# A change to a kernel

A Trainium2 kernel in raw Bass. Each change is traced through the code before it is run; then its result is given, and at the end why.

## The inputs

From the reference program:

~~~python
D_MODEL = 1024
BATCH = 1
SEQ = 512
DEPTH = 1
N_META = 16
CHUNK = 128
PAD_FRONT = CHUNK - N_META
D_MIX = D_MODEL
RET_HEADS = 4
RET_DK = D_MIX // 2 // RET_HEADS
RET_DV = D_MIX // 2 // RET_HEADS
MLSTM_HEADS = 4
MLSTM_DH = D_MIX // 2 // MLSTM_HEADS
CONV_K = 5
N_EXPERTS = 16
EC_CAPACITY = 2
D_FF = 128 * ((8 * D_MODEL // 3 + 127) // 128)
ROPE_BASE = 10000.0
EPS = 1e-6
NEG = -1e30
RET_QK = RET_HEADS * RET_DK
RET_V = RET_HEADS * RET_DV
ML_W = MLSTM_HEADS * MLSTM_DH
N_GATES = 4 * MLSTM_HEADS
PROJ_SIZES = (RET_QK, RET_QK, RET_V, RET_V, ML_W, ML_W, ML_W, ML_W, N_GATES)
PROJ_COLS = sum(PROJ_SIZES)
SPLIT_AT = tuple(int(s) for s in np.cumsum(PROJ_SIZES)[:-1])
N_MEM = 256
SSD_D_INNER = D_MODEL
SSD_HEAD_DIM = 64
SSD_HEADS = SSD_D_INNER // SSD_HEAD_DIM
SSD_GROUPS = 4
SSD_HEADS_PER_GROUP = SSD_HEADS // SSD_GROUPS
SSD_STATE = 128
SSD_CONV = 4
SSD_CHUNK = 128
SSD_CONV_DIM = SSD_D_INNER + 2 * SSD_GROUPS * SSD_STATE
DIL_HEADS_PER_GROUP = 4
def setup_inputs(seed=0):
    out = dict(first_inputs(seed))
    for name, value in second_inputs(seed + 1).items():
        if name != "x":
            out[name + "_2"] = value
    return out
def setup_inputs(seed=0):
    import zlib
    import numpy as np
    out = dict(_drawn_inputs(seed))
    spreads = {}
    factors = {'conv_b': 3.337,
     'dil_q_norm_w_2': 6.268,
     'dil_k_norm_w_2': 6.015,
     'mem_norm_w_2': 5.351,
     'mem_q_norm_w_2': 7.268,
     'mem_k_norm_w_2': 5.875,
     'ssd_conv_b_2': 8.0,
     'ssd_d_2': 8.0,
     'ssd_norm_w_2': 5.457,
     'norm_ffn_w_2': 3.942}
    for name, (base, spread) in spreads.items():
        noise = np.random.default_rng([zlib.crc32(name.encode()), seed]).standard_normal(out[name].shape)
        drawn = base * np.exp(spread * noise) if base else spread * noise
        out[name] = jnp.asarray(drawn.astype(out[name].dtype))
    for name, factor in factors.items():
        out[name] = (out[name] * factor).astype(out[name].dtype)
    return out
~~~

## The kernel

This version passes the check below. Parts that the changes do not touch are left out, as marked.

~~~python
from contextlib import ExitStack, contextmanager
import concourse.bass as bass
from concourse import mybir
ALU = mybir.AluOpType
ACT = mybir.ActivationFunctionType
F32 = mybir.dt.float32
I32 = mybir.dt.int32
U32 = mybir.dt.uint32
F32R = mybir.dt.float32r
AX_X = mybir.AxisListType.X
P = 128
D = 1024
KD = D // P
SEQ = 512
META = 16
TOK = SEQ + META
# ... lines 17 to 19 left out
NT = SEQ // P
# ... lines 21 to 49 left out
    def ps(self, name, shape, dt=F32):
        return self.stack.enter_context(self.nc.psum_tensor(f"{self.name}_{name}", shape, dt))
# ... lines 52 to 55 left out
    before = nc.snapshot_sems()
# ... lines 57 to 79 left out
def normalise(nc, name, x, tiles, gain_col, ident, xT, gain_row=None, kept=None):
    n_tiles = len(tiles)
    split = isinstance(xT, tuple)
    with Stage(nc, name) as st:
# ... lines 84 to 98 left out
        def part(buf, n):
# ... lines 100 to 104 left out
        with nc.Block() as block:
            @block.scalar
            def _(act):
# ... lines 108 to 115 left out
                for n in range(n_tiles if split else 0):
# ... lines 117 to 120 left out
                    act.copy(part(xT[0], n), to_split(n)).then_inc(high_done, 1)
            @block.vector
            def _(dve):
# ... lines 124 to 126 left out
                order(dve.tensor_scalar(ssq[:, :], ssq[:, :], 1.0 / D, EPS, ALU.mult, ALU.add))
# ... lines 128 to 139 left out
                def evacuate(n):
# ... lines 141 to 143 left out
                    if split:
# ... lines 145 to 147 left out
                        dve.tensor_tensor(part(xT[1], n), to_split(n), part(xT[0], n).bitcast(F32),
                                          ALU.subtract).then_inc(evac_done, 1)
                    elif kept is None:
                        dve.tensor_tensor(part(xT, n), turned_of(n), gain, ALU.mult).then_inc(evac_done, 1)
                    else:
                        dve.tensor_copy(part(xT, n), turned_of(n)).then_inc(evac_done, 1)
# ... lines 154 to 174 left out
        self.col, self.rows, self.parts, self.tokens, self.after = col, rows, parts, tokens, after
# ... lines 176 to 179 left out
def added_chunks(w, source, x, tiles):
    return [(w[:, :, n * 256:(n + 1) * 256], source, token_jobs(
        tiles, 256, lambda nc, i, r, ps, n=n: nc.vector.tensor_tensor(
            x[:r, i, n * 256:(n + 1) * 256], x[:r, i, n * 256:(n + 1) * 256], ps, ALU.add), "dve"))
# ... lines 184 to 277 left out
    def __init__(self, nc, st, name, chunks, banks=3, wide=256, k_max=KD):
        self.nc, self.chunks, self.banks = nc, chunks, banks
        self.jobs = [(c, job) for c, (_, _, js) in enumerate(chunks) for job in js]
        self.first, self.last = {}, {}
# ... lines 282 to 429 left out
def split_of(st, name, shape, side="left"):
# ... lines 431 to 445 left out
def head_norm(dve, order, act_sem, dve_sem, y, tiles, stats, moments, inv):
# ... lines 447 to 451 left out
    order(dve.tensor_scalar(inv[:, :], moments[:, :, 1], EPS, None, ALU.add))
# ... lines 453 to 460 left out
def retention(nc, io, rqk, rv, rg, y):
    scale = float(P) ** -0.5
    n_t = len(ALL_TILES)
    with Stage(nc, "ret") as st:
# ... lines 465 to 481 left out
        mixed = st.ps("mixed", [P, 4, 512])
        landed, rot_half, rotated, abs_done, soft_done, arg_done = (
            st.sem(s) for s in ("landed", "rot_half", "rotated", "abs_done", "soft_done", "arg_done"))
        exp_done, decay_ready, scored, weighted_ready, mix_done, mix_out = (
            st.sem(s) for s in ("exp_done", "decay_ready", "scored", "weighted_ready", "mix_done", "mix_out"))
        var_ready, root_ready, dve_order, act_order = (
            st.sem(s) for s in ("var_ready", "root_ready", "dve_order", "act_order"))
        with nc.Block() as block:
# ... lines 490 to 498 left out
            def _(act):
# ... lines 500 to 508 left out
                for h in range(HEADS):
                    act.wait_ge(arg_done, h + 1)
                    act.activation(arg[:, :], arg[:, :], ACT.Exp).then_inc(exp_done, 1)
                    for n, (i, rows, _) in enumerate(ALL_TILES):
                        m = h * n_t + n
                        act.wait_ge(mix_done, m + 1)
                        act.copy(y[:rows, i, h * P:(h + 1) * P], mixed[:rows, m % 4, 0:P]).then_inc(mix_out, 1)
# ... lines 516 to 518 left out
            def _(dve):
# ... lines 520 to 522 left out
                for g in range(2):
# ... lines 524 to 528 left out
                    dve.tensor_tensor(x, x, swapped[:, :, :], ALU.add).then_inc(rotated, 1)
# ... lines 530 to 533 left out
                for h in range(HEADS):
                    order(dve.tensor_scalar(arg[:, :], ahead[:, :], lg[:, h:h + 1], None, ALU.mult))
                    dve.scalar_tensor_tensor(arg[:, :], behind[:, :], lg[:, HEADS + h:HEADS + h + 1], arg[:, :],
                                             ALU.mult, ALU.add).then_inc(arg_done, 1)
# ... lines 538 to 542 left out
                    for n, (_, rows, col) in enumerate(ALL_TILES):
                        m = h * n_t + n
                        dve.wait_ge(scored, m + 1)
                        if h >= 2:
                            dve.wait_ge(mix_done, n_t * (h - 1))
# ... lines 548 to 553 left out
                dve.wait_ge(mix_out, n_t * HEADS)
# ... lines 555 to 559 left out
            def _(pe):
                pe.wait_ge(rotated, 2)
                for h in range(HEADS):
# ... lines 563 to 572 left out
                    for n, (_, rows, col) in enumerate(ALL_TILES):
                        m = h * n_t + n
                        if m >= 4:
                            pe.wait_ge(mix_out, m - 3)
                        for s, (si, srows, _) in enumerate(ALL_TILES):
                            last = pe.matmul(mixed[:rows, m % 4, 0:P], weighted[:srows, h % 2, s, col:col + rows],
                                             rv[:srows, si, h * P:(h + 1) * P],
                                             start=(s == 0), stop=(s == n_t - 1))
                        last.then_inc(mix_done, 1)
def mlstm_gates(nc, io, cols, gates, ident, g_col, exp_col, max_rows, scratch):
    with Stage(nc, "mlg") as st:
# ... lines 584 to 594 left out
        with nc.Block() as block:
            @block.vector
            def _(dve):
                order = InOrder(dve, dve_order)
                order(dve.memset(ones[:, :], 1.0))
                for g in range(4):
                    order(dve.tensor_scalar(gates[:, g, :], gates[:, g, :], cols[:HEADS, first + g:first + g + 1],
                                            None, ALU.add))
# ... lines 603 to 607 left out
                for d in range(2):
                    def way(ap):
                        return ap if d == 0 else ap[:, ::-1]
                    order(dve.tensor_tensor_scan(way(run[:, d, :]), ones[:, :], way(lf[:, d, :]), 0.0,
                                                 ALU.mult, ALU.add))
# ... lines 613 to 615 left out
                    order(dve.tensor_tensor(rows4[:, 2 + d, :], run[:, d, :], top[:, d, :], ALU.add))
# ... lines 617 to 648 left out
def conv_silu(nc, name, padded, n_tiles, taps, tokens, weight, bias, out):
    with Stage(nc, name) as st:
        acc = st.sb("acc", [P, 2, tokens])
        conv_done, silu_done, dve_order = st.sem("conv_done"), st.sem("silu_done"), st.sem("dve_order")
        with nc.Block() as block:
            @block.vector
            def _(dve):
                order = InOrder(dve, dve_order)
                for c in range(n_tiles):
# ... lines 658 to 660 left out
                    order(dve.tensor_scalar(a, padded[:, c, 0:tokens], weight(c, 0), bias(c), ALU.mult, ALU.add))
                    for j in range(1, taps):
                        ins = dve.scalar_tensor_tensor(a, padded[:, c, j:j + tokens], weight(c, j), a,
                                                       ALU.mult, ALU.add)
# ... lines 665 to 682 left out
def mlstm(nc, io, qk, v1, mo, y, g_col, exp_col, max_rows):
# ... lines 684 to 687 left out
    with Stage(nc, "mls") as st:
        raw = st.sb("raw", [P, n_t, TOK])
        arg = st.sb("arg", [P, 3, TOK])
        weight = st.sb("weight", [P, 2, n_t, TOK])
# ... lines 692 to 698 left out
        mixed = st.ps("mixed", [P, 4, 512])
        landed, scored, raw_ready, arg_ready, exp_ready, weight_ready, mix_done, mix_out = (
            st.sem(s) for s in ("landed", "scored", "raw_ready", "arg_ready", "exp_ready", "weight_ready",
                                "mix_done", "mix_out"))
# ... lines 703 to 706 left out
        with nc.Block() as block:
# ... lines 708 to 733 left out
            def _(dve):
# ... lines 735 to 747 left out
                def weigh(p, n):
# ... lines 749 to 753 left out
                    if p >= 2:
                        dve.wait_ge(mix_done, n_t * (p - 1))
                    if n == 0:
                        dve.wait_ge(raw_ready, n_t * (h + 1))
                    order(dve.tensor_tensor(weight[:rows, p % 2, n, lo:hi], arg[:rows, m % 3, lo:hi],
                                            raw[:rows, n, lo:hi], ALU.mult))
                    dve.tensor_tensor(weight[:rows, p % 2, n, col:col + rows],
                                      weight[:rows, p % 2, n, col:col + rows], keep[:rows, d, 0:rows],
                                      ALU.mult).then_inc(weight_ready, 1)
                def take_out(p):
                    h, d = passes[p]
                    for n, (i, rows, _) in enumerate(order_of):
                        m = p * n_t + n
                        dve.wait_ge(mix_done, m + 1)
                        ps = mixed[:rows, m % 4, :]
# ... lines 769 to 776 left out
                        else:
                            ins = dve.scalar_tensor_tensor(out, ps[:, 0:P], c, out, ALU.mult, ALU.add)
                        ins.then_inc(mix_out, 1)
                        dve.wait_ge(mix_out, m + 1)
# ... lines 781 to 796 left out
            def _(pe):
# ... lines 798 to 807 left out
                def mix(p):
                    h, d = passes[p]
                    pe.wait_ge(weight_ready, n_t * (p + 1))
                    for n, (_, rows, col) in enumerate(order_of):
                        m = p * n_t + n
                        if m >= 4:
                            pe.wait_ge(mix_out, m - 3)
                        keys = range(0, n + 1) if d == 0 else range(n, n_t)
                        for s in keys:
                            si, srows, _ = order_of[s]
                            last = pe.matmul(mixed[:rows, m % 4, 0:P + 1],
                                             weight[:srows, p % 2, s, col:col + rows], v1[:srows, si, h, :],
                                             start=(s == keys[0]), stop=(s == keys[-1]))
                        last.then_inc(mix_done, 1)
# ... lines 822 to 827 left out
def turn_rows(nc, name, x, tiles, ident, xT, k_tiles=KD):
    split = isinstance(xT, tuple)
    with Stage(nc, name) as st:
# ... lines 831 to 834 left out
        def part(buf, n):
            _, rows, col = tiles[n]
            return buf[:, :, col:col + rows]
        with nc.Block() as block:
# ... lines 839 to 848 left out
            def _(act):
                for n in range(len(tiles) if split else 0):
                    act.wait_ge(turn_done, n + 1)
                    act.copy(part(xT[0], n), turned_of(n)).then_inc(high_done, 1)
            @block.vector
            def _(dve):
                for n in range(len(tiles)):
                    if split:
                        dve.wait_ge(high_done, n + 1)
                        dve.tensor_tensor(part(xT[1], n), turned_of(n), part(xT[0], n).bitcast(F32),
                                          ALU.subtract).then_inc(taken, 1)
                    else:
                        dve.wait_ge(turn_done, n + 1)
                        dve.tensor_copy(part(xT, n), turned_of(n)).then_inc(taken, 1)
def route(nc, io, h, h_dram, u, u_dram, uT, ident, slot_gate, slot_tok):
    n_t = len(ALL_TILES)
    with Stage(nc, "route") as st:
# ... lines 866 to 879 left out
        with nc.Block() as block:
# ... lines 881 to 909 left out
            def _(dve):
# ... lines 911 to 920 left out
                order(dve.tensor_reduce(total[:, :], logits[:, :, :], AX_X, ALU.add))
# ... lines 922 to 950 left out
def expert_ffn(nc, io, u_dram, slot_gate, slot_tok, ident, h_dram):
# ... lines 952 to 970 left out
    with Stage(nc, "ffn") as st:
# ... lines 972 to 1018 left out
        with nc.Block() as block:
# ... lines 1020 to 1032 left out
            def _(pool):
# ... lines 1034 to 1041 left out
                def store(e):
# ... lines 1043 to 1046 left out
                    pool.indirect_dma_start(h_dram, bass.IndirectOffsetOnAxis(ap=y_rows[:, 0:1], axis=0),
                                            result[:, :], None, compute_op=ALU.add).then_inc(y_added, 16)
# ... lines 1049 to 1299 left out
SSD_HEADS = 16
SSD_HD = D // SSD_HEADS
SSD_GROUPS = 4
SSD_RATIO = SSD_HEADS // SSD_GROUPS
# ... lines 1304 to 1317 left out
OFF_DQ = OFF_DT + SSD_HEADS
# ... lines 1319 to 1331 left out
def rms_groups(nc, name, xs, groups, width, gain, feed=None):
    n = len(xs)
    with Stage(nc, name) as st:
# ... lines 1335 to 1340 left out
        with nc.Block() as block:
# ... lines 1342 to 1354 left out
            def _(dve):
                order = InOrder(dve, dve_order)
                for i in range(n):
                    dve.wait_ge(squared, i + 1)
                    dve.tensor_reduce(ssq[:, i, :], grouped(squares[:, i % 2, :]), AX_X, ALU.add
                                      ).then_inc(summed, 1)
                dve.wait_ge(summed, n)
                order(dve.tensor_scalar(ssq[:, :, :], ssq[:, :, :], 1.0 / width, EPS, ALU.mult, ALU.add))
# ... lines 1363 to 1383 left out
def ssd_prepare(nc, io, cols, dt_raw, xbc, ident, acum_col, xs, x_dt, scratch, x_stored, feed):
    with Stage(nc, "ssp") as st:
        dt = st.sb("dt", [SSD_HEADS, SEQ])
        soft = st.sb("soft", [SSD_HEADS, SEQ])
        acum = st.sb("acum", [SSD_HEADS, SEQ])
        ones = st.sb("ones", [SSD_HEADS, SEQ])
        a = st.sb("a", [SSD_HEADS, 1])
        dt_col = st.sb("dt_col", [P, NT, SSD_HEADS])
        small = st.ps("small", [P, NT, 2, SSD_HEADS])
        turned = st.ps("turned", [P, 2, D])
        abs_done, soft_done, a_done, rows_done, cols_turned, x_turned, x_out, stored, dve_order, act_order = (
            st.sem(s) for s in ("abs_done", "soft_done", "a_done", "rows_done", "cols_turned", "x_turned", "x_out",
                                "stored", "dve_order", "act_order"))
        bias, a_log = COLS_2["dt_bias"][0], COLS_2["a_log"][0]
        with nc.Block() as block:
            @block.vector
            def _(dve):
                order = InOrder(dve, dve_order)
                order(dve.memset(ones[:, :], 1.0))
                order(dve.tensor_scalar(dt_raw[:, :], dt_raw[:, :], cols[:SSD_HEADS, bias:bias + 1], None, ALU.add))
                dve.scalar_tensor_tensor(soft[:, :], dt_raw[:, :], -1.0, dt_raw[:, :], ALU.mult,
                                         ALU.max).then_inc(abs_done, 1)
                dve.wait_ge(soft_done, 1)
                order(dve.scalar_tensor_tensor(dt[:, :], dt_raw[:, :], 0.0, soft[:, :], ALU.max, ALU.add))
                dve.wait_ge(a_done, 1)
                order(dve.tensor_scalar(soft[:, :], dt[:, :], a[:, :], -1.0, ALU.mult, ALU.mult))
                dve.tensor_tensor_scan(acum[:, :], ones[:, :], soft[:, :], 0.0, ALU.mult, ALU.add
                                       ).then_inc(rows_done, 1)
                dve.wait_ge(cols_turned, 1)
                order(dve.tensor_copy(acum_col[:, :, :], small[:, :, 0, :]))
                order(dve.tensor_copy(dt_col[:, :, :], small[:, :, 1, :]))
                dve.wait_ge(x_stored, 16)
                for i in range(NT):
                    dve.wait_ge(x_turned, i + 1)
                    order(dve.tensor_copy(xs[:, i, :], turned[:, i % 2, :]))
                    dve.sem_inc(x_out, 1)
                    order(dve.tensor_tensor(
                        x_dt[:, i, :].rearrange("p (h e) -> p h e", h=SSD_HEADS),
                        xs[:, i, :].rearrange("p (h e) -> p h e", h=SSD_HEADS),
                        dt_col[:, i, :].unsqueeze(2).broadcast_to([P, SSD_HEADS, SSD_HD]), ALU.mult))
                    feed.dve(dve, i, NT)
            @block.scalar
            def _(act):
                order = InOrder(act, act_order)
                act.activation(a[:, :], cols[:SSD_HEADS, a_log:a_log + 1], ACT.Exp).then_inc(a_done, 1)
                act.wait_ge(abs_done, 1)
                order(act.activation(soft[:, :], soft[:, :], ACT.Exp, scale=-1.0))
                act.activation(soft[:, :], soft[:, :], ACT.Ln, bias=1.0).then_inc(soft_done, 1)
                feed.act(act)
            @block.gpsimd
            def _(pool):
                feed.pool(pool)
            @block.tensor
            def _(pe):
                def turn_x(i):
                    if i >= 2:
                        pe.wait_ge(x_out, i - 1)
                    for k in range(KD):
                        last = pe.transpose(turned[:, i % 2, k * P:(k + 1) * P], xbc[:, k, i * P:(i + 1) * P],
                                            ident[:, :])
                    last.then_inc(x_turned, 1)
                turn_x(0)
                turn_x(1)
                feed.pe(pe, 0, 4)
                feed.pe(pe, 1, 4)
                pe.wait_ge(rows_done, 1)
                for i in range(NT):
                    pe.transpose(small[:, i, 0, :], acum[:, i * P:(i + 1) * P], ident[:SSD_HEADS, :SSD_HEADS])
                    last = pe.transpose(small[:, i, 1, :], dt[:, i * P:(i + 1) * P], ident[:SSD_HEADS, :SSD_HEADS])
                last.then_inc(cols_turned, 1)
                feed.pe(pe, 2, 4)
                turn_x(2)
                feed.pe(pe, 3, 4)
                turn_x(3)
            @block.sync
            def _(sp):
                feed.sp(sp, 0, 2)
                sp.wait_ge(rows_done, 1)
                sp.dma_start(scratch, acum[:, :]).then_inc(stored, 16)
                feed.sp(sp, 1, 2)
                sp.wait_ge(stored, 16)
def ssd(nc, io, xbc, acum_dram, acum_col, x_dt, z, y, feed, z_end):
    ring = 2 * SSD_RATIO
    with Stage(nc, "ssd") as st:
        raw = st.sb("raw", [P, NT, SEQ])
        arg = st.sb("arg", [P, 3, SEQ])
        weight = st.sb("weight", [P, 2, NT, SEQ])
# ... lines 1471 to 1477 stand in the diff
        rows_in = [st.sem("rows_in0"), st.sem("rows_in1")]
        with nc.Block() as block:
            @block.sync
            def _(sp):
                def rows_of(group):
                    if group >= 2:
                        sp.wait_ge(arg_ready, NT * SSD_RATIO * (group - 1))
                    for hd in range(group * SSD_RATIO, (group + 1) * SSD_RATIO):
                        sp.dma_start(xbc[:, hd % ring, :], acum_dram[hd:hd + 1, :].partition_broadcast(P)
                                     ).then_inc(rows_in[group % 2], 16)
                rows_of(0)
                sp.dma_start(keep[:, :, :], io["c_keep"]).then_inc(landed, 16)
                sp.dma_start(skip[:, :], io["ssd_d_row"].partition_broadcast(P)).then_inc(landed, 16)
                rows_of(1)
                for p in range(SSD_HEADS):
                    feed.sp(sp, p, SSD_HEADS)
                    if p in (SSD_RATIO, 2 * SSD_RATIO):
                        rows_of(p // SSD_RATIO + 1)
                sp.wait_ge(landed, 32)
            @block.gpsimd
            def _(pool):
                feed.pool(pool)
            @block.scalar
            def _(act):
                for p in range(SSD_HEADS):
                    g = p // SSD_RATIO
                    if p % SSD_RATIO == 0:
                        if p:
                            act.wait_ge(weight_ready, NT * p)
                        for n in range(NT):
                            act.wait_ge(scored, g * NT + n + 1)
                            act.copy(raw[:, n, n * P:], scores[:, (g * NT + n) % 2, n * P:]).then_inc(raw_ready, 1)
                    for n in range(NT):
                        m = p * NT + n
                        act.wait_ge(arg_ready, m + 1)
                        act.activation(arg[:, m % 3, n * P:], arg[:, m % 3, n * P:], ACT.Exp
                                       ).then_inc(exp_ready, 1)
                    feed.act(act, p, SSD_HEADS)
            @block.vector
            def _(dve):
                order = InOrder(dve, dve_order)
                dve.wait_ge(landed, 32)
                def exponents(p, n):
                    m = p * NT + n
                    if m >= 3:
                        dve.wait_ge(weight_ready, m - 2)
                    if n == 0 and p % SSD_RATIO == 0:
                        group = p // SSD_RATIO
                        dve.wait_ge(rows_in[group % 2], 16 * SSD_RATIO * (group // 2 + 1))
                    dve.tensor_scalar(arg[:, m % 3, n * P:], xbc[:, p % ring, n * P:], acum_col[:, n, p:p + 1], 0.0,
                                      ALU.subtract, ALU.min).then_inc(arg_ready, 1)
                def weigh(p, n):
                    m = p * NT + n
                    dve.wait_ge(exp_ready, m + 1)
                    if p >= 2:
                        dve.wait_ge(mix_done, NT * (p - 1))
                    dve.tensor_tensor(weight[:, p % 2, n, n * P:], arg[:, m % 3, n * P:], raw[:, n, n * P:],
                                      ALU.mult).then_inc(weight_ready, 1)
                def take_out(p):
                    part = slice(p * SSD_HD, (p + 1) * SSD_HD)
                    for i in range(NT):
# ... lines 1539 to 1545 stand in the diff
                    if p % SSD_RATIO == 0:
                        dve.wait_ge(raw_ready, NT * (p // SSD_RATIO + 1))
                        for n in range(NT):
                            order(dve.tensor_tensor(raw[:, n, n * P:(n + 1) * P], raw[:, n, n * P:(n + 1) * P],
                                                    keep[:, 0, :], ALU.mult))
                    for n in range(NT):
                        if n + 2 < NT:
                            exponents(p, n + 2)
                        weigh(p, n)
                    if p:
                        take_out(p - 1)
                    feed.dve(dve, p, SSD_HEADS)
                take_out(SSD_HEADS - 1)
                dve.wait_ge(mix_out, NT * SSD_HEADS)
                feed.wait_for(dve, z_end - 1)
                for i in range(NT):
                    order(dve.tensor_tensor(y[:, i, :], y[:, i, :], z[:, i, :], ALU.mult))
            @block.tensor
            def _(pe):
                def score(g):
                    for n in range(NT):
                        m = g * NT + n
                        if m >= 2:
                            pe.wait_ge(raw_ready, m - 1)
                        pe.matmul(scores[:, m % 2, n * P:], xbc[:, KD + g, n * P:(n + 1) * P],
                                  xbc[:, KD + SSD_GROUPS + g, n * P:SEQ], start=True, stop=True
                                  ).then_inc(scored, 1)
                def mix(p):
# ... lines 1574 to 1583 stand in the diff
                for p in range(SSD_HEADS):
                    feed.pe(pe, p, SSD_HEADS)
                    if p % SSD_RATIO == SSD_RATIO - 1 and p + 1 < SSD_HEADS:
                        score(p // SSD_RATIO + 1)
                    mix(p)
def rope(nc, io, qk):
    heads = 2 * DIL_HEADS
    two_pi = (6.28125, 0.00193500518798828125, 3.0199159819567e-07)
    magic = 1.5 * 2.0 ** 23
    pi = 3.1415925
    with Stage(nc, "rope") as st:
        pos_i = st.sb("pos_i", [P, NT], I32)
        pos = st.sb("pos", [P, NT])
        inv = st.sb("inv", [P, ROT_HALF])
        ang = st.sb("ang", [P, NT, ROT_HALF])
        turns = st.sb("turns", [P, 2, NT, ROT_HALF])
        rest = st.sb("rest", [P, 2, NT, ROT_HALF])
        a, b, c, d = (st.sb(s, [P, heads, ROT_HALF]) for s in "abcd")
        landed, reduced, sines, dve_order = (st.sem(s) for s in ("landed", "reduced", "sines", "dve_order"))
        with nc.Block() as block:
            @block.sync
            def _(sp):
                sp.dma_start(pos_i[:, :], io["positions"]).then_inc(landed, 16)
                sp.dma_start(inv[:, :], io["c_inv"].partition_broadcast(P)).then_inc(landed, 16)
                sp.wait_ge(landed, 32)
            @block.vector
            def _(dve):
                order = InOrder(dve, dve_order)
                dve.wait_ge(landed, 32)
                order(dve.tensor_copy(pos[:, :], pos_i[:, :]))
                order(dve.tensor_tensor(ang[:, :, :], pos[:, :].unsqueeze(2).broadcast_to([P, NT, ROT_HALF]),
                                        inv[:, :].unsqueeze(1).broadcast_to([P, NT, ROT_HALF]), ALU.mult))
                for w in range(2):
                    t, r = turns[:, w, :, :], rest[:, w, :, :]
                    order(dve.tensor_scalar(t, ang[:, :, :], 0.15915494309189535, 0.25 * w, ALU.mult, ALU.add))
                    order(dve.tensor_scalar(t, t, magic, None, ALU.add))
                    order(dve.tensor_scalar(t, t, magic, None, ALU.subtract))
                    order(dve.scalar_tensor_tensor(r, t, -two_pi[0], ang[:, :, :], ALU.mult, ALU.add))
                    order(dve.scalar_tensor_tensor(r, t, -two_pi[1], r, ALU.mult, ALU.add))
                    order(dve.scalar_tensor_tensor(r, t, -two_pi[2], r, ALU.mult, ALU.add))
                    if w:
                        order(dve.tensor_scalar(r, r, 1.5707963267948966, None, ALU.add))
                    order(dve.tensor_scalar(r, r, pi, -pi, ALU.min, ALU.max))
                dve.sem_inc(reduced, 1)
                dve.wait_ge(sines, 1)
                for i in range(NT):
                    x1, x2 = qk[:, i, :, 0:ROT_HALF], qk[:, i, :, ROT_HALF:ROT]
                    sin = rest[:, 0, i, :].unsqueeze(1).broadcast_to([P, heads, ROT_HALF])
                    cos = rest[:, 1, i, :].unsqueeze(1).broadcast_to([P, heads, ROT_HALF])
                    order(dve.tensor_tensor(a[:, :, :], x1, cos, ALU.mult))
                    order(dve.tensor_tensor(b[:, :, :], x2, sin, ALU.mult))
                    order(dve.tensor_tensor(c[:, :, :], x2, cos, ALU.mult))
                    order(dve.tensor_tensor(d[:, :, :], x1, sin, ALU.mult))
                    order(dve.tensor_tensor(x1, a[:, :, :], b[:, :, :], ALU.subtract))
                    order(dve.tensor_tensor(x2, c[:, :, :], d[:, :, :], ALU.add))
            @block.scalar
            def _(act):
                act.wait_ge(reduced, 1)
                act.activation(rest[:, :, :, :], rest[:, :, :, :], ACT.Sin).then_inc(sines, 1)
def attend(nc, name, units, ident, groups, wide, scale):
    n_u = len(units)
    with Stage(nc, name) as st:
        s = st.sb("s", [P, 2, groups, wide])
        pT = st.sb("pT", [P, 2, groups, wide])
        peak = st.sb("peak", [P, 2])
        total = st.sb("total", [P, 2])
        scores = st.ps("scores", [P, groups, 512])
        turned = st.ps("turned", [P, groups, 512])
        mixed = st.ps("mixed", [P, 2, 512])
        scored, masked, peaked, exped, turn_done, turn_out, mix_done, mix_out, dve_order = (
            st.sem(x) for x in ("scored", "masked", "peaked", "exped", "turn_done", "turn_out", "mix_done",
                                "mix_out", "dve_order"))
        with nc.Block() as block:
            @block.tensor
            def _(pe):
                def score(u):
                    pieces, w, _, _, _ = units[u]
                    if u:
                        pe.wait_ge(masked, u)
                    for g in range(groups):
# ... lines 1664 to 1676 left out
                def mix(u):
                    _, w, _, values, out = units[u]
                    pe.wait_ge(turn_out, u + 1)
                    if u >= 2:
                        pe.wait_ge(mix_out, u - 1)
                    blocks = [(g, n) for g in range(groups) for n in range(w // P)]
                    for g, n in blocks:
                        last = pe.matmul(mixed[:, u % 2, 0:out.shape[1]], pT[:, u % 2, g, n * P:(n + 1) * P],
                                         values(g, n), start=((g, n) == blocks[0]), stop=((g, n) == blocks[-1]))
                    last.then_inc(mix_done, 1)
# ... lines 1687 to 1694 left out
            def _(dve):
                order = InOrder(dve, dve_order)
                for u in range(n_u + 2):
                    if u < n_u:
# ... lines 1699 to 1705 left out
                        else:
                            order(dve.scalar_tensor_tensor(now, scores[:, :, 0:w], scale, mask, ALU.mult, ALU.add))
# ... lines 1708 to 1711 left out
                    if u >= 2:
                        v, out = u - 2, units[u - 2][4]
                        dve.wait_ge(mix_done, v + 1)
                        order(dve.reciprocal(total[:, v % 2:v % 2 + 1], total[:, v % 2:v % 2 + 1]))
                        order(dve.tensor_scalar(out, mixed[:, v % 2, 0:out.shape[1]], total[:, v % 2:v % 2 + 1],
                                                None, ALU.mult))
                        dve.sem_inc(mix_out, 1)
            @block.scalar
            def _(act):
                for u in range(n_u + 1):
                    if u < n_u:
                        w = units[u][1]
                        act.wait_ge(peaked, u + 1)
                        if u >= 2:
                            act.wait_ge(mix_out, u - 1)
# ... lines 1727 to 1729 left out
                    if u >= 1:
                        v, w = u - 1, units[u - 1][1]
                        act.wait_ge(turn_done, v + 1)
                        if v >= 2:
                            act.wait_ge(mix_done, v - 1)
# ... lines 1735 to 1775 left out
G_TOK = 4
G_GROUPS = DTOK // G_TOK
G_BATCH = 16
# ... lines 1779 to 1794 left out
    last = SEL_PIECES - 1
# ... lines 1796 to 1799 left out
    before = {"dot": ("finish", 0), "coef": ("dot", PEER_SLOTS - 1), "acc": ("coef", 0)}
# ... lines 1801 to 1836 left out
class Selection:
    def __init__(self, nc, io, st, sc, cand):
# ... lines 1839 to 1846 left out
        self.part = st.sb("part", [P, 2, H, T], U32)
# ... lines 1848 to 1876 left out
    def piece(self, i, n, turned):
        H, T, order, dve = PEER_HEADS, PEER_TOP, self.order, self.dve
        part, partf, picked, top, cand = self.part, self.partf, self.picked, self.top, self.cand
# ... lines 1880 to 1886 left out
        elif n == 10:
            order(dve.tensor_copy(self.ixf[:, :, :], self.ix[:, :, :]))
            v4 = self.v[:, :, :].rearrange("p (h c) t -> p h c t", c=2)
            order(dve.tensor_tensor(cand[:, :, :, :], v4[:, :, 0, :].unsqueeze(3).broadcast_to([P, H, T, T]),
                                    v4[:, :, 1, :].unsqueeze(2).broadcast_to([P, H, T, T]), ALU.add))
# ... lines 1892 to 1894 left out
        elif n == 16:
            order(dve.tensor_scalar(part[:, 0, :, :], self.pos[:, :, :], 4, None, ALU.logical_shift_right))
            order(dve.tensor_scalar(part[:, 1, :, :], self.pos[:, :, :], T - 1, None, ALU.bitwise_and))
            order(dve.tensor_copy(partf[:, :, :, :], part[:, :, :, :]))
# ... lines 1899 to 1902 left out
        elif n < 23:
# ... lines 1904 to 1914 left out
            else:
                order(dve.tensor_reduce(picked[:, c, :, :], match, AX_X, ALU.add))
        else:
            if i == 0:
                for a, b in ((0, 1), (1, 0)):
                    order(dve.scalar_tensor_tensor(
                        self.row_f[:, a, :].rearrange("p (h t) -> p h t", h=H), picked[:, a, :, :], float(PEER_KEYS),
                        picked[:, b, :, :], ALU.mult, ALU.add))
# ... lines 1923 to 1927 left out
    def finish(self, i, turned):
# ... lines 1929 to 1934 left out
        order(dve.tensor_reduce(self.total[:, :], t, AX_X, ALU.add))
# ... lines 1936 to 1939 left out
def peer_experts(nc, io, hn, hnT, h, ident, score_dram, a_dram, g_dram, h_dram, out):
# ... lines 1941 to 1947 left out
    with Stage(nc, "peer") as st:
# ... lines 1949 to 1960 left out
        ps = st.ps("ps", [P, 8, 512])
# ... lines 1962 to 1990 left out
        with nc.Block() as block:
# ... lines 1992 to 2087 left out
            def _(pe):
# ... lines 2089 to 2130 left out
                for b in range(PAIRS):
# ... lines 2132 to 2136 left out
                    for t in range(DENSE):
                        for j in range(2):
                            for part, c in ((c_high, 0), (c_low, 1)):
                                lhs = part[:, b % 2, j, t * P:(t + 1) * P]
# ... lines 2141 to 2151 left out
            def _(act):
                act.wait_ge(select.iota_in, 16)
                for q in range(PEER_BLOCKS + 2):
# ... lines 2155 to 2170 left out
                    for task in (plan[q - 1] if 1 <= q <= PEER_BLOCKS else ()):
# ... lines 2172 to 2180 left out
                        elif task[0] == "g":
                            n = group_no[task]
                            batch, part = divmod(n, G_BATCH // G_TOK)
# ... lines 2184 to 2186 left out
                            act.copy(staged[:, batch % 2, :, part * G_TOK:(part + 1) * G_TOK],
# ... lines 2188 to 2222 left out
            def _(dve):
                accumulated = 0
                for q in range(PEER_BLOCKS):
# ... lines 2226 to 2235 left out
                    for task in plan[q]:
# ... lines 2237 to 2262 left out
                        elif kind == "acc":
# ... lines 2264 to 2266 left out
                            dve.scalar_tensor_tensor(h[:, DENSE, :], rows[n % ROW_RING], coef[:, task[1]:task[1] + 1],
                                                     h[:, DENSE, :], ALU.mult, ALU.add).then_inc(row_used, 1)
                dve.wait_ge(h_back, 16)
                for t in range(DENSE):
                    dve.wait_ge(tile_summed, t + 1)
                    dve.tensor_tensor(h[:, t, :].rearrange("p (a b) -> p a b", a=2),
                                      h[:, t, :].rearrange("p (a b) -> p a b", a=2),
                                      ps[:, 2 * t:2 * t + 2, :], ALU.add).then_inc(added, 1)
def second_block(nc, io, x, ident, out, dbg=None):
# ... lines 2276 to 2280 left out
    acum_dram = nc.dram_tensor("scratch_acum", [SSD_HEADS, SEQ], F32).ap()
# ... lines 2282 to 2286 left out
    with Stage(nc, "b2") as st:
# ... lines 2288 to 2292 left out
        with Stage(nc, "branches") as br:
# ... lines 2294 to 2297 left out
            with own_semaphores(nc), Stage(nc, "ssdbuf") as s1:
# ... lines 2299 to 2301 left out
                dt_raw = s1.sb("dt_raw", [SSD_HEADS, SEQ])
                acum_col = s1.sb("acum_col", [P, NT, SSD_HEADS])
# ... lines 2304 to 2306 left out
                def convolved(t):
                    def emit(nc, ps):
# ... lines 2309 to 2312 left out
                        for back in range(SSD_CONV):
                            j = SSD_CONV - 1 - back
                            tap = cols[:, w0 + t * SSD_CONV + j:w0 + t * SSD_CONV + j + 1]
                            if back == 0:
                                ins = nc.vector.tensor_scalar(a, ps, tap, cols[:, b0 + t:b0 + t + 1],
                                                              ALU.mult, ALU.add)
                            else:
                                nc.vector.wait_ge(conv_done, done + back - t)
                                ins = nc.vector.scalar_tensor_tensor(a[:, back:SEQ], ps[:, 0:SEQ - back], tap,
                                                                     a[:, back:SEQ], ALU.mult, ALU.add)
# ... lines 2323 to 2337 left out
                chunks.append((w_cols(OFF_DT, SSD_HEADS), uT, [
                    Job("channel", 0, SSD_HEADS, lambda nc, ps: nc.vector.tensor_copy(dt_raw[:, :], ps), "dve")]))
# ... lines 2340 to 2440 left out
            with own_semaphores(nc), Stage(nc, "mergebuf") as s1:
# ... lines 2442 to 2446 left out
                def gated_product(nc, i, ps, cols, first):
# ... lines 2448 to 2452 left out
                    return nc.vector.tensor_tensor(merged[:, i, cols], merged[:, i, cols], gate[:, i, :], ALU.add)
# ... lines 2454 to 2532 left out
def layouts(inputs):
# ... lines 2534 to 2539 left out
    heads[:SSD_HEADS, 0] = inputs["ssd_dt_bias_2"][0]
    heads[:SSD_HEADS, 1] = inputs["ssd_a_log_2"][0]
# ... lines 2542 to 2575 left out
~~~

## The check

Each version is built for the chip and then run in the instruction-level simulator with its race detector on. The run must end, and the outputs must be finite and agree with the reference within bounds. A version can fail by a data race, a semaphore race, a deadlock, NaN or inf, wrong values, a read of memory that it has not written, or a refusal by the build. The simulator fills memory that was never written with NaN and refuses most reads of bytes that still belong to an earlier tile.

## Change 1, to the kernel above

~~~diff
--- before.py
+++ after.py
@@ -1471,7 +1471,7 @@
         keep = st.sb("keep", [P, 2, P])
         skip = st.sb("skip", [P, SSD_HEADS])
         scores = st.ps("scores", [P, 2, 512])
-        mixed = st.ps("mixed", [P, 3, 512])
+        mixed = st.ps("mixed", [P, 2, 2, 256])
         landed, scored, raw_ready, arg_ready, exp_ready, weight_ready, mix_done, mix_out, dve_order = (
             st.sem(s) for s in ("landed", "scored", "raw_ready", "arg_ready", "exp_ready", "weight_ready",
                                 "mix_done", "mix_out", "dve_order"))
@@ -1539,7 +1539,7 @@
                         m = p * NT + i
                         dve.wait_ge(mix_done, m + 1)
                         dve.scalar_tensor_tensor(y[:, i, part], y[:, i, part], skip[:, p:p + 1],
-                                                 mixed[:, m % 3, 0:SSD_HD], ALU.mult, ALU.add).then_inc(mix_out, 1)
+                                                 mixed[:, m % 2, m // 2 % 2, 0:SSD_HD], ALU.mult, ALU.add).then_inc(mix_out, 1)
                 for p in range(SSD_HEADS):
                     exponents(p, 0)
                     exponents(p, 1)
@@ -1574,10 +1574,10 @@
                     pe.wait_ge(weight_ready, NT * (p + 1))
                     for i in range(NT):
                         m = p * NT + i
-                        if m >= 3:
-                            pe.wait_ge(mix_out, m - 2)
+                        if m >= 4:
+                            pe.wait_ge(mix_out, m - 3)
                         for n in range(i + 1):
-                            last = pe.matmul(mixed[:, m % 3, 0:SSD_HD], weight[:, p % 2, n, i * P:(i + 1) * P],
+                            last = pe.matmul(mixed[:, m % 2, m // 2 % 2, 0:SSD_HD], weight[:, p % 2, n, i * P:(i + 1) * P],
                                              x_dt[:, n, p * SSD_HD:(p + 1) * SSD_HD], start=(n == 0), stop=(n == i))
                         last.then_inc(mix_done, 1)
                 score(0)
~~~

### Trace

1. The hunks in order.
 - Hunk 1: the PSUM tensor `mixed` goes from `[P, 3, 512]` to `[P, 2, 2, 256]`, fp32. `scores` and the semaphores stay.
 - Hunk 2: `take_out` on the Vector queue reads `mixed[:, m % 2, m // 2 % 2, 0:SSD_HD]` in place of `mixed[:, m % 3, ...]`.
 - Hunk 3: `mix` on the Tensor queue writes the same new index, and its guard goes from `m >= 3`, `mix_out >= m - 2` to `m >= 4`, `mix_out >= m - 3`.

2. Space and banks. The old size was 3 * 512 * 4 = 6144 bytes per partition, three banks. The new one is 2 * 2 * 256 * 4 = 4096 bytes, two banks. The second index steps 1024 bytes inside one 2 KiB bank. `SSD_HD` = 1024 // 16 = 64, so each output is 256 bytes at offset 0 or 1024 of a bank. It crosses no boundary and demand falls by one bank.

3. Operands. `m // 2 % 2` parses as `(m // 2) % 2`, which is 0 or 1. Both sides yield `[128, 64]`, matching `x_dt[:, n, ...]` of 64 columns and `y[:, i, part]`. The Vector instruction has one PSUM input, `mixed`; `y` and `skip` are in SBUF. Nothing is illegal there.

4. Slot map by m:
 - m=0: bank 0, half 0
 - m=1: bank 1, half 0
 - m=2: bank 0, half 1
 - m=3: bank 1, half 1
 - m=4: bank 0, half 0
 - m=5: bank 1, half 0
 - m=63: bank 1, half 1

 The byte period is 4, while the bank period is 2.

5. Are the bytes safe on reuse? The write of m=4 waits `mix_out >= 1`, and `mix_out` reaches 1 when the read of m=0 completes. The write of m=63 waits `mix_out >= 60`, so the read of m=59 is complete. Distance 4 is guarded by `m - 3`, so no live bytes are overwritten.

6. Do accumulation bits suffer? A `start=True` matmul clears the bits of the whole bank on the quadrants written. Starting m=2 clears bits of m=0's half, but the group of m=0 has already issued its `stop` matmul and matmuls complete in order. Only one group is open at a time, and data is not cleared. Sums stay right.

7. Can a Tensor write and a Vector read meet in one bank? For p=1, `mix(1)` begins after `weight_ready >= 8`. On the Vector queue the eighth weigh precedes `take_out(0)`, so the reads of m=0..3 come after that increment and run beside `mix(1)`.
 - Tensor m=4 (bank 0) needs only `mix_out >= 1`. Vector has then finished m=0 and still has m=1 (bank 1), m=2 (bank 0) and m=3 (bank 1) to read. Its wait for m=2 is `mix_done >= 3`, already met by `mix(0)`. The read of m=2 in bank 0, half 1 and the write of m=4 in bank 0, half 0 have no wait between them in either direction.
 - Tensor m=5 (bank 1) needs `mix_out >= 2`; the read of m=3, also bank 1, is unordered with it.

8. Could another wait close that? Ordering write m=4 after read m=2 would need `mix_out >= 3`; the line gives 1. Ordering the read before the write would need Vector to wait for `mix_done >= 5`; it waits for 3. `weight_ready >= 8` precedes all of `take_out(0)`, and `raw_ready` concerns only `scores` and `raw`. The body of `feed.pe` is left out; it is called before `mix(p)` and could order m=5 against a read of m=3 in `take_out` only through a wait not printed.

9. A middle and a last trip. At p=8, m=32 (bank 0) waits `mix_out >= 29`, so m=30 (bank 0) may be under read. At p=15, m=60 waits `mix_out >= 57`, and m=58 in bank 0 may be unread. The pair recurs every pass. In the old form m used bank m % 3 and waited for m-3 to be read, so each live product had a bank to itself.

10. What the hardware rule says: the PSUM page of the Trainium skill states that a Tensor write and a Vector read in the same bank and quadrant collide even at disjoint columns, and that guards must go by bank and quadrant, not by address. Both accesses here cover all 128 partitions, so all four quadrants are shared.

11. Other places. `weight` reuse still waits `mix_done >= NT * (p - 1)`. The total of `mix_out` stays 64, matching the final `NT * SSD_HEADS`. For deadlock: m=4 needs one read, which needs only `mix_done >= 1`, and the guard is looser than before, so no cycle arises.

12. Weighing: byte lifetimes, bits, shapes and counts hold. The one fault is the bank shared by products m and m+2 with a guard sized for four separate slots. The forecast is a PSUM bank conflict between the matmul into `mixed` and the read in `take_out`, first possible at pass 1. The remaining doubt is whether the checker compares by bank or only by bytes.

Verdict before the run: it fails with a data race (chance of passing: 14 in 100).

### Result

The version failed with a data race.

~~~text
PsumBankConflict: PSUM bank conflict (core 0): DVE READ(ssd_mixed) and the earlier PE WRITE(ssd_mixed) both use PSUM bank 5, partitions 0-31, and nothing orders them: the earlier instruction is PE instruction #10849 and engine DVE is only synchronized with PE instructions through #10844.
Prior Instruction I-9605 :  PE Matmult out=[dt.float32@ssd_mixed_set+256:[[1024, 128], [1, 64]]] in=[dt.float32@ssdbuf2_x_dt_set+2048:[[4096, 128], [1, 64]], dt.float32@ssd_weight_set+1280:[[4096, 128], [1, 128]]] start_tensor_calc=False stop_tensor_calc=True tile_size=(128, 128) tile_position=(0, 0)  update:S[ssd_mix_done]++1
Current Instruction I-9090 : DVE TensorScalarPtr wait:S[ssd_mix_done]>=1 out=[dt.float32@top_h_set:[[5120, 128], [1, 64]]] in=[dt.float32@top_h_set:[[5120, 128], [1, 64]], dt.float32@ssd_skip_set:[[16, 128], [1, 1]], dt.float32@ssd_mixed_set:[[1024, 128], [1, 64]]] op0=AluOpType.mult reverse0=False op1=AluOpType.add reverse1=False apply_transpose=False is_tensor_scalar_addr=False is_scalar_tensor_tensor=True is_tensor_tensor_scan=False negate_second_output=False  update:S[ssd_mix_out]++1
~~~

## Trying a fix

Steps 7 and 12 name this pair, m and m+2, but date it too late. The PE write at `ssd_mixed_set+256` is m=2 (weight offset 1280: n=2, i=2); the DVE read, waiting `ssd_mix_done>=1`, is m=0. Pass 0 has no guard there; every m+2 must wait for read m.

~~~diff
--- before.py
+++ after.py
@@ -1575,6 +1575,6 @@
                     for i in range(NT):
                         m = p * NT + i
-                        if m >= 4:
-                            pe.wait_ge(mix_out, m - 3)
+                        if m >= 2:
+                            pe.wait_ge(mix_out, m - 1)
                         for n in range(i + 1):
                             last = pe.matmul(mixed[:, m % 2, m // 2 % 2, 0:SSD_HD], weight[:, p % 2, n, i * P:(i + 1) * P],
~~~

Write m now starts after the read of m-2, the last user of its bank, so no matmul meets a read there; the four half-bank slots stay. The new risk is deadlock. Within pass p, m=4p+3 needs read 4p+1, which needs only `mix_done >= 4p+2`. The old guard already made m=4p+3 await the first read of `take_out(p)`, so the feed order carries over. A pass is very likely. Chance of passing: 94 in 100.

The patched version passed the check.

The run confirms that `mix_out >= m - 1` from m=2 removes the reported conflict with no deadlock in the simulator; the patched version was not run on a chip. It cures the fault. The two-bank layout stays, but Tensor runs at most two products ahead, where it could run three ahead before change 1, so the halves add no depth.

The forecast's "The old guard" is true of `m - 2`, not of the failing version's `m - 3`. "needs only" omits `weigh(p + 1)`, ahead on the Vector queue.

## Why change 1 failed

The Trainium skill's PSUM page gives the rule: accesses by two engines to one bank and quadrant must be ordered, whatever the columns. Before the change each of three products had its own bank, and `mix_out >= m - 2` freed it.

By that page a chip is exposed too: an overlap raises `PSUM_COLLISION` and can corrupt the read. How often they would overlap was not measured.

The trace in hindsight. Steps 7 and 10 decided it: a bank shared by m and m+2 behind a guard sized for four slots.
- Step 12 is false in "first possible at pass 1": m=2 and m=3 of pass 0 have no `mix_out` wait in the failing version.
- Step 8 is false in "Ordering the read before the write would need Vector to wait for `mix_done >= 5`". That wait would put the read after the write of m=4; read first needs `mix_out >= 3` on the Tensor queue.

The pairs of steps 7 and 9 are also unordered by the printed waits, and the patched version orders them by the same line. The message settles step 12's doubt: the checker compares by bank and partitions, not by bytes alone.

To carry over. When PSUM slots that two engines use share a bank and a quadrant, recompute the write-to-read guard for the bank's reuse distance rather than the slot's, and start at the first trips, where a condition such as `m >= 4` leaves writes with no guard.
